# A change to a kernel

A Trainium2 kernel in Tile. Each change is traced through the code before it is run; then its result is given, and at the end why.

## The inputs

From the reference program:

~~~python
D_MODEL = 1024
BATCH = 1
SEQ = 512
DEPTH = 1
CHUNK = 64
GMLP_GROUPS = 8
GMLP_GROUP_DIM = 64
GMLP_WIDTH = GMLP_GROUPS * GMLP_GROUP_DIM
GMLP_BLOCK = 128
DIFF_HEADS = 8
DIFF_QK_DIM = 64
DIFF_V_DIM = 2 * DIFF_QK_DIM
DIFF_QK_WIDTH = DIFF_HEADS * 2 * DIFF_QK_DIM
DIFF_WIDTH = DIFF_HEADS * DIFF_V_DIM
Q_BLOCK = 128
N_GROUPS = 4
EXPERTS_PER_GROUP = 8
N_EXPERTS = N_GROUPS * EXPERTS_PER_GROUP
EXPERT_TOPK = 2
EXPERT_HIDDEN = 512
DISPATCH_BLOCK = 256
ALPHA = (2.0 * DEPTH) ** 0.25
BETA = (8.0 * DEPTH) ** -0.25
LN_EPS = 1e-5
RMS_EPS = 1e-5
OFF_U = 0
OFF_V = OFF_U + GMLP_WIDTH
OFF_Q = OFF_V + GMLP_WIDTH
OFF_K = OFF_Q + DIFF_QK_WIDTH
OFF_VAL = OFF_K + DIFF_QK_WIDTH
OFF_GA = OFF_VAL + DIFF_WIDTH
OFF_GB = OFF_GA + D_MODEL
IN_WIDTH = OFF_GB + D_MODEL
kernel_name = 'hybrid_gmlp_diffattn_hmoe_deepnorm'
~~~

The reference program's inputs, by name, type and shape:

~~~text
x: float32 [1, 512, 1024]
w_in: float32 [1, 1024, 6144]
b_in: float32 [1, 6144]
sg_ln_g: float32 [1, 512]
sg_ln_b: float32 [1, 512]
sg_w: float32 [1, 8, 128, 128]
sg_b: float32 [1, 8, 128]
w_branch_a: float32 [1, 512, 1024]
lam_q1: float32 [1, 64]
lam_k1: float32 [1, 64]
lam_q2: float32 [1, 64]
lam_k2: float32 [1, 64]
subln_g: float32 [1, 128]
w_branch_b: float32 [1, 1024, 1024]
w_out: float32 [1, 1024, 1024]
ln1_g: float32 [1, 1024]
ln1_b: float32 [1, 1024]
w_group: float32 [1, 1024, 4]
b_group: float32 [1, 4]
w_expert: float32 [1, 1024, 32]
b_expert: float32 [1, 32]
w_gate: float32 [1, 32, 1024, 512]
w_up: float32 [1, 32, 1024, 512]
w_down: float32 [1, 32, 512, 1024]
ln2_g: float32 [1, 1024]
ln2_b: float32 [1, 1024]
~~~

## The kernel

This version passes the check below. Parts that the changes do not touch are left out, as marked.

~~~python
import math
from contextlib import ExitStack
import concourse.bass as bass
import concourse.tile as tile
from concourse import mybir
from concourse.bass import ds
from concourse._compat import with_exitstack
F32 = mybir.dt.float32
F32R = mybir.dt.float32r
BF = mybir.dt.bfloat16
F16 = mybir.dt.float16
I32 = mybir.dt.int32
U32 = mybir.dt.uint32
AF = mybir.ActivationFunctionType
OP = mybir.AluOpType
AX = mybir.AxisListType.X
PS = bass.MemoryType.PSUM
T = 512
D = 1024
NT = 4
HEADS = 8
E = 32
FF = 512
CAP = 64
ALPHA = 2.0 ** 0.25
# ... lines 26 to 32 stand in the diff
def dram(ap, offset, dims):
    return bass.AP(tensor=ap.tensor, offset=ap.offset + offset, ap=dims)
@with_exitstack
def hybrid_block(ctx: ExitStack, tc: tile.TileContext, x, w_in, b_in, sg_ln_g, sg_ln_b, sg_w, sg_b,
                 w_branch_a, lam_q1, lam_k1, lam_q2, lam_k2, subln_g, w_branch_b, w_out,
                 ln1_g, ln1_b, w_group, b_group, w_expert, b_expert, w_gate, w_up, w_down,
# ... lines 39 to 41 left out
    V, S, G, P = nc.vector, nc.scalar, nc.gpsimd, nc.tensor
    psum = ctx.enter_context(tc.tile_pool(name="psum", bufs=1, space=PS))
    def bank(tag):
        return psum.tile([128, 512], F32, name="ps_" + tag, tag=tag, bufs=4)
# ... lines 46 to 48 left out
    const = ctx.enter_context(tc.tile_pool(name="const", bufs=1, side="left"))
    ident = const.tile([128, 128], F32, name="ident")
    G.memset(ident, 0.0)
    G.affine_select(out=ident, in_=ident, pattern=[[-1, 128]], compare_op=OP.not_equal, fill=1.0,
                    base=0, channel_multiplier=1)
    eps_c = const.tile([128, 1], F32, name="eps_c")
    G.memset(eps_c, EPS)
    def bcast(pool, src, off, n, name, **kw):
# ... lines 57 to 65 stand in the diff
    def slot(tag, dtype=F32, shape=(128, 4, 512)):
        pool = big
        if tag in ("Z0", "Z1", "E0"):
            pool = late
        elif tag in ("E1", "E2"):
            pool = late2
        elif tag in ("E3", "E4"):
            pool = late3
        elif tag[0] == "S":
            pool = sTp
        elif tag[0] == "F":
            pool = rx
        return pool.tile(list(shape), dtype, name="s" + tag, tag=tag)
# ... lines 79 to 86 left out
    def split(src, hi, lo):
        S.copy(hi, src)
        V.tensor_sub(lo, src, hi.bitcast(F32))
# ... lines 90 to 92 left out
    def wload(parts):
        raw = big.tile([128, 2, 512], F32, name="wraw", tag="raw", bufs=2)
        c = 0
        for src, row0, ld, col0, n in parts:
            nc.sync.dma_start(raw[:, :, c:c + n], dram(src, row0 * ld + col0, [[ld, 128], [128 * ld, 2], [1, n]]))
            c += n
        return raw
    def wsplit(raw, nsplit=3):
        w = slot(f"W{wcount[0] % nsplit}", F32R, [128, 2] + list(raw.shape[1:]))
# ... lines 102 to 105 left out
        P.matmul(o, lhsT=lh, rhs=rh, start=first, stop=False)
        P.matmul(o, lhsT=lh, rhs=rl, start=False, stop=False)
        P.matmul(o, lhsT=ll, rhs=rh, start=False, stop=last)
# ... lines 109 to 111 left out
    X = [slot(f"X{i}", F32R) for i in range(4)]
# ... lines 113 to 119 left out
    def transpose_x(d, xs):
        pt = bank("w")
# ... lines 122 to 135 left out
    G.iota(dist, pattern=[[-1, 512]], base=384, channel_multiplier=1, allow_small_or_imprecise_dtypes=True)
# ... lines 137 to 159 left out
    for i, src in enumerate((lam_q1, lam_k1, lam_q2, lam_k2)):
        G.dma_start(lq[:, i, :], dram(src, 0, [[0, 128], [1, 64]]))
    def lambda_value():
        lscr, lsum, lexp = lbuf[:, 256:320], lbuf[:, 320:322], lbuf[:, 322:324]
        for i in range(2):
            V.scalar_tensor_tensor(lscr, lq[:, 2 * i], 1.0, lq[:, 2 * i + 1], op0=OP.mult, op1=OP.mult,
                                   accum_out=lsum[:, i:i + 1])
# ... lines 167 to 173 left out
    for part in (1, 0):
# ... lines 175 to 208 left out
    def start_qk(acc, xs):
# ... lines 210 to 222 left out
        cs = [slice(c * 128, (c + 1) * 128) for c in range(4)]
        for kk in range(2):
# ... lines 225 to 237 left out
    def project_qk(u):
        acc = [bank("acc") for _ in range(4)]
        xs = {}
        for k2 in range(4):
# ... lines 242 to 253 left out
            for c in range(4):
                for kk in range(2):
                    k = 2 * k2 + kk
                    cs = slice(c * 128, (c + 1) * 128)
# ... lines 258 to 264 left out
    def take_qk(u, c, ps):
# ... lines 266 to 272 left out
        S.activation(hi, ps, AF.Identity, bias=b)
# ... lines 274 to 276 left out
        else:
            for i in range(2):
                rows = slice(64 * i, 64 * i + 64)
# ... lines 280 to 287 left out
        for dst, src in moves:
# ... lines 289 to 319 left out
    def head_steps(base, h, QS, K1, K2, vh, vl, at_once=False):
# ... lines 321 to 336 left out
        def exps(qt):
            for c in range(2):
                j = qt * 2 + c
                S.activation(ee[qt][c], ee[qt][c], AF.Exp, bias=small["nmx"][:, j:j + 1], scale=-1.0,
                             accum_out=small["sm"][:, j:j + 1])
# ... lines 342 to 351 left out
        def transposed(g):
            pt = bank("w")
# ... lines 354 to 394 left out
    def mean_squares(o32):
        pm = bank("w")
        for r in range(2):
# ... lines 398 to 400 left out
            for c in range(4):
                P.matmul(pm[32 * c:32 * c + 32, :], lhsT=strip[:, r], rhs=sq[c], start=r == 0, stop=r == 1,
                         skip_group_check=True)
        return pm
    def sublayer_norm(o32, pm):
# ... lines 406 to 410 left out
        G.iota(hw[:, 0].rearrange("p (r c) n -> p r c n", r=2), pattern=[[1, 2], [32, 4], [0, 128]], base=0,
               channel_multiplier=-1, allow_small_or_imprecise_dtypes=True)
# ... lines 413 to 496 left out
    for g in range(2):
        pt = bank("w")
# ... lines 499 to 523 left out
    for g in range(8):
        pm = bank("w")
        gs = slice(g * 64, (g + 1) * 64)
        po = pm[:, :256].rearrange("p (n c) -> p n c", n=4)
        mm3(po, wsT[g // 4][0][:, g % 4], wsT[g // 4][1][:, g % 4], vvh[:, :, gs], vvl[:, :, gs], True, True)
        V.scalar_tensor_tensor(vv[:, :, gs], po, bs[:, g:g + 1], uu[:, :, gs], op0=OP.add, op1=OP.mult)
    for f in range(4):
        pt = bank("w")
        for t in range(NT):
            P.transpose(pt[:, t * 128:(t + 1) * 128], vv[:, t, f * 128:(f + 1) * 128], ident)
        split(pt, *zT[f])
# ... lines 535 to 542 left out
    h = [hp.tile([128, D], F32, name=f"h{t}") for t in range(NT)]
    sTp = mkpool(ctx, "sTp", "left")
    S_ = [slot(f"S{i}", F32R) for i in range(4)]
    sT = [(S_[f // 2][:, 2 * (f % 2)], S_[f // 2][:, 2 * (f % 2) + 1]) for f in range(8)]
    slot("E1")
    slot("E2")
# ... lines 549 to 555 left out
    def big4(i, name, shape=(128, 2, T)):
        return (rp1 if i else rp0).tile(list(shape), F32, name=name, tag=f"t{i}")
    big4(0, "part")
    LA = rq.tile([128, NT, 40], F32, name="LA")
    M8 = rq.tile([128, NT, 2, 8], F32, name="M8")
    wb = rq.tile([128, NT, E], F32, name="wb")
    gx = rq.tile([128, NT, 8], F32, name="gx")
    gw = rq.tile([128, 3, NT], F32, name="gw")
    G.memset(LA, -BIG)
    AHEAD = 21
    ring = ["E0", "E1", "E2", "O0", "O1", "O2", "O3", "Z0", "Z1", "X0", "X1", "X2", "X3", "S0", "S1"]
    chunks, loaded = {}, set()
    def ring_at(i):
# ... lines 569 to 602 stand in the diff
            if tag == "raw":
                held[tag] = [big.tile([128, 2, 512], F32, name="craw", tag="raw", bufs=2) for _ in range(2)]
            elif tag == "F1":
                held[tag] = [slot(tag, F32, (128, 2, 512))]
            else:
                c = whole[tag] = slot(tag, F32, (128, 2, 2, 512))
                held[tag] = [c[:, kk] for kk in range(2)]
        return held[tag]
    def load_half(i, kk):
        if (i, kk) not in loaded:
            loaded.add((i, kk))
            if i not in chunks:
                chunks[i] = [None, None]
            if i == 1:
                chunks[i][kk] = halves(("F1", "raw")[kk])[kk]
            else:
# ... lines 619 to 625 stand in the diff
                loaded.update(((i, 0), (i, 1)))
# ... lines 627 to 640 stand in the diff
            front += [(w_in, k2 * 256, 6144, OFF_GB + 512, 512) for k2 in range(4)]
        front += [(w_branch_b, k2 * 256, 1024, n * 512, 512) for k2 in range(4)]
        front += [(w_branch_a, k2 * 256, 1024, n * 512, 512) for k2 in range(2)]
        front += [(w_in, k2 * 256, 6144, OFF_GA + n * 512, 512) for k2 in range(4)]
    w_out0 = len(front)
    front += [(w_out, (v % 4) * 256, 1024, (v // 4) * 512, 512) for v in range(8)]
    raws, units = {}, {}
    def front_load(i):
        if i < len(front):
            raws[i] = wload([front[i]])
            c = i - w_out0 + 10
            if 5 <= c < 15:
                load_chunks(c, c + 1)
# ... lines 654 to 665 left out
    desc = const.tile([128, 32], F32, name="desc")
    G.iota(desc, pattern=[[-1, 32]], base=32, channel_multiplier=0, allow_small_or_imprecise_dtypes=True)
    eid = const.tile([128, E], F32, name="eid")
    G.iota(eid, pattern=[[1, E]], base=0, channel_multiplier=0, allow_small_or_imprecise_dtypes=True)
    grp = const.tile([128, E], F32, name="grp")
    G.iota(grp.rearrange("p (g e) -> p g e", g=4), pattern=[[1, 4], [0, 8]], base=0, channel_multiplier=0,
           allow_small_or_imprecise_dtypes=True)
    io1 = const.tile([128, CAP], F32, name="io1")
    G.iota(io1, pattern=[[1, CAP]], base=1, channel_multiplier=0, allow_small_or_imprecise_dtypes=True)
    ones_b = const.tile([128, 128], BF, name="ones_b")
    G.memset(ones_b, 1.0)
    tri = const.tile([128, 128], BF, name="tri")
    G.affine_select(out=tri, in_=ones_b, pattern=[[1, 128]], compare_op=OP.is_gt, fill=0.0, base=0,
                    channel_multiplier=-1)
# ... lines 680 to 690 stand in the diff
    nc.sync.dma_start(wr[:, :, 0:32], dram(w_expert, 0, [[32, 128], [128 * 32, 8], [1, 32]]))
    tmp = big4(2, "tmp")[:, 0]
    gbr, ones_f, br = tmp[0:16, 0:128], tmp[:, 128:256], tmp[:, 256:292]
    G.dma_start(gbr[0:8], dram(ln1_g, 0, [[128, 8], [1, 128]]))
    G.dma_start(gbr[8:16], dram(ln1_b, 0, [[128, 8], [1, 128]]))
    G.dma_start(br[:, 32:36], dram(b_group, 0, [[0, 128], [1, 4]]))
    G.dma_start(br[:, 0:32], dram(b_expert, 0, [[0, 128], [1, 32]]))
    G.memset(ones_f, 1.0)
    rc_ = rq.tile([128, 36], F32, name="rc")
    gbx = const.tile([128, 3, 8], F32, name="gbx")
    gbc = rq.tile([128, 2, 8], F32, name="gbc")
    for i, src in ((0, ln1_g), (2, ln1_b)):
        G.dma_start(gbx[:, i], dram(src, 0, [[4, 128], [512, 2], [1, 4]]))
    def fold_router():
        pgb = bank("w")
        P.transpose(pgb[:, :16], gbr, ident[:16, :16])
        V.tensor_copy(gbc, pgb[:, 0:16].rearrange("p (a b) -> p a b", a=2))
        V.tensor_scalar(gbx[:, 1], gbx[:, 0], 1.0 / HSCALE, None, op0=OP.mult)
        V.tensor_tensor(wr[:, :, 36:72], wr[:, :, 0:36], gbc[:, 1, :, None].to_broadcast([128, 8, 36]), op=OP.mult)
        V.tensor_tensor(wr[:, :, 0:36], wr[:, :, 0:36], gbc[:, 0, :, None].to_broadcast([128, 8, 36]), op=OP.mult)
    def router_sums():
# ... lines 712 to 716 left out
        V.scalar_tensor_tensor(wc, psc[:, None, 0:36].to_broadcast([128, 8, 36]), -1.0 / D, wc, op0=OP.mult, op1=OP.add)
    def fm_product(us, rhs, tag, done=None, between={}):
        acc = [bank(tag) for _ in range(4)]
        for k2, u in enumerate(us):
            hi, lo = u if isinstance(u, tuple) else front_unit(u)
            for c in range(4):
                cs = slice(c * 128, (c + 1) * 128)
                for kk in range(2):
                    k = 2 * k2 + kk
# ... lines 726 to 732 left out
    def branches(n, between):
        part = [big4(c, f"part{c}") for c in range(2)]
        pc = [part[c // 2][:, c % 2] for c in range(4)]
        at = 11 * n
# ... lines 737 to 759 left out
    first = branches(0, {(0, 1): fold_router, (1, 1): router_sums})
# ... lines 761 to 780 left out
        for i, src in enumerate((ln1_g, ln1_b)):
# ... lines 782 to 786 left out
        for kk in range(2):
# ... lines 788 to 791 left out
        V.scalar_tensor_tensor(hn, hn, ALPHA, acc[t], op0=OP.mult, op1=OP.add)
    def stats(n, t):
        V.bn_stats(st1[t][:, n], h[t][:, n * 512:(n + 1) * 512])
    def transposes(n, t):
        pt = bank("acc")
        for i in range(4):
            P.transpose(pt[:, i * 128:(i + 1) * 128], h[t][:, n * 512 + i * 128:n * 512 + (i + 1) * 128], ident)
        if n:
            hT = rx.tile([128, 4, 128], F32, name="hT1")
        else:
            if t % 2 == 0:
                hTs[t // 2] = big4(0, "hT", (128, 2, 4, 128))
            hT = hTs[t // 2][:, t % 2]
        S.copy(hT, pt.rearrange("p (a b) -> p a b", a=4))
        return hT
    def logits_mm(n, t):
        pl = bank("acc")
        if n:
            P.matmul(pl[:, :36], lhsT=ident, rhs=LA[:, t, :36], start=True, stop=False)
# ... lines 811 to 816 left out
    def choose(t, pl, rstd):
        L, m8, o1 = LA[:, t], M8[:, t], O1[:, t]
        V.scalar_tensor_tensor(L[:, :36], pl[:, :36], rstd, rc_, op0=OP.mult, op1=OP.add)
        if "L" in dbg:
            nc.sync.dma_start(dbg["L"][t], L[:, :36])
        i8 = rq.tile([128, 2, 8], U32, name="i8", bufs=2)
        M = rq.tile([128, E], F32, name="M", bufs=2)
        V.max(out=m8[:, 0], in_=L[:, 32:40])
        V.max_index(out=i8[:, 0], in_max=m8[:, 0], in_values=L[:, 32:40])
        V.tensor_scalar(M, grp, i8[:, 0, 0:1], -BIG, op0=OP.not_equal, op1=OP.mult)
        V.tensor_add(M, M, L[:, 0:32])
        V.max(out=m8[:, 1], in_=M)
        V.max_index(out=i8[:, 1], in_max=m8[:, 1], in_values=M)
        V.tensor_scalar(o1, eid, i8[:, 1, 0:1], None, op0=OP.is_equal)
        V.scalar_tensor_tensor(sel[:, t], eid, i8[:, 1, 1:2], o1, op0=OP.is_equal, op1=OP.add)
    def rank_mm(t):
        pr = bank("acc")
        for s in range(t):
            P.matmul(pr[:, :E], lhsT=ones_b, rhs=sel[:, s], start=s == 0, stop=False)
        P.matmul(pr[:, :E], lhsT=tri, rhs=sel[:, t], start=t == 0, stop=True)
        return pr
    def rank(t, pr):
        V.scalar_tensor_tensor(RS[:, t], pr[:, :E], 1.0, sel[:, t], op0=OP.add, op1=OP.mult)
        V.tensor_tensor(oh0[:, t].rearrange("p (e s) -> p e s", e=2), io1[:, None, :].to_broadcast([128, 2, CAP]),
                        RS[:, t, 0:2, None].to_broadcast([128, 2, CAP]), op=OP.is_equal)
# ... lines 842 to 858 stand in the diff
        V.tensor_tensor(gx[:, :, 0:4], LA[:, :, 32:36], M8[:, :, 0, 0:1].to_broadcast([128, NT, 4]), op=OP.subtract)
        V.tensor_sub(gx[:, :, 4:5], M8[:, :, 1, 1:2], M8[:, :, 1, 0:1])
        S.activation(gx[:, :, 0:5], gx[:, :, 0:5], AF.Exp)
        S.activation(warm, eps_c, AF.Silu)
    def gate_weights():
        gs, w1, w2 = [gw[:, i] for i in range(3)]
        V.tensor_reduce(gs, gx[:, :, 0:4], axis=AX, op=OP.add)
        ex = gx[:, :, 4]
        V.scalar_tensor_tensor(w1, ex, 1.0, gs, op0=OP.add, op1=OP.mult)
        V.reciprocal(w1, w1)
        V.tensor_mul(w2, w1, ex)
        V.tensor_sub(wb, sel, O1)
# ... lines 871 to 883 stand in the diff
        V.bn_aggr(mvs[t], st1[t])
        rstds[t] = rq.tile([128, 1], F32, name="l1rstd", bufs=2)
        S.activation(rstds[t], mvs[t][:, 1:2], AF.Sqrt, bias=eps_c)
    def inverse1(t):
        V.reciprocal(rstds[t], rstds[t])
    def norm1(t):
        nb = rq.tile([128, 1], F32, name="l1nb", bufs=2)
        V.tensor_scalar(nb, mvs[t][:, 0:1], rstds[t], -1.0, op0=OP.mult, op1=OP.mult)
        S.activation(h[t], h[t], AF.Identity, bias=nb, scale=rstds[t])
    with tc.manual_schedule():
        S.activation(warm, eps_c, AF.Sqrt)
        load_chunks(0, 1)
# ... lines 896 to 914 left out
        load_chunks(15, 17)
        load_half(1, 1)
        load_lgb(0)
        load_chunks(17, 18)
# ... lines 919 to 921 left out
        for t in range(NT):
# ... lines 923 to 934 left out
            if t == 2:
                oh0 = rx.tile([128, NT, CAP * 2], F32, name="oh0")
# ... lines 937 to 941 left out
        load_chunks(18, 22)
        t = NT - 1
        pg = [bank("w"), bank("w")]
        hT1[t] = transposes(1, t)
        norm1(t)
        gather0_mm(pg, 0)
# ... lines 948 to 950 left out
        gather0_mm(pg, 1)
        gather0_mm(pg, 2, range(4))
        rank_of(t)
        gather0_mm(pg, 2, range(4, 8))
        gather0_mm(pg, 3)
        xe = evacuate(pg, True)
# ... lines 957 to 974 stand in the diff
        gate_weights()
    assert len(ring) + 1 == AHEAD
    p4.close()
    late3 = mkpool(ctx, "late3", "right")
    slot("E3")
    slot("E4")
    mw = mkpool(ctx, "mw", "left")
    HS = [late3.tile([128, 4, D], F16, name=f"hs{i}", tag=f"E{3 + i}") for i in range(2)]
    hs = {}
    y = h
    for tag in ("ohi", "olo"):
        mw.tile([128, 512], F32, name=tag, tag=tag)
    for i in range(2):
        mw.tile([128, NT, 2, CAP], F16, name="oh", tag="oh", bufs=2)
    def part_block(v, d):
        return v[:, d % 4 * 256 + d // 4 * 128:d % 4 * 256 + d // 4 * 128 + 128]
    def split_h(t):
# ... lines 992 to 994 left out
        S.activation(ha, hp, AF.Copy, scale=HSCALE)
        V.scalar_tensor_tensor(hb, hp, HSCALE, ha, op0=OP.mult, op1=OP.subtract)
    load_lgb(1)
    def scale_h(eng, t, n):
        cs = slice(n * 512, (n + 1) * 512)
# ... lines 1000 to 1008 stand in the diff
            for t in range(NT):
                for j in range(2):
                    P.matmul(pg[d // 4][:, (d % 4) * 128:(d % 4 + 1) * 128], lhsT=part_block(hs[t][j], d),
                             rhs=ohf[:, t], start=d % 4 == 0 and t == 0 and j == 0, stop=t == NT - 1 and j == 1,
# ... lines 1013 to 1025 stand in the diff
        V.tensor_scalar(ohT, tok1, tid, None, op0=OP.is_equal)
        return ohT
    def glu(pg, pu, scale=1.0 / WSCALE):
        sl = mw.tile([128, FF], F32, name="sl", tag="olo")
        S.activation(sl, pg, AF.Silu)
        V.scalar_tensor_tensor(sl, sl, scale, pu, op0=OP.mult, op1=OP.mult)
        return sl
    def glu_transpose(sl, tag="w", hT=None, wide=True):
        pt = bank(tag)
        for f in range(4):
            P.transpose(pt[:, f * 128:(f + 1) * 128], sl[:, f::4] if wide else sl[:, f * 128:(f + 1) * 128], ident)
        if hT is None:
            hT = mv.tile([128, 4, 128], F32, name="hT", tag="xh")
        S.copy(hT, pt.rearrange("p (a b) -> p a b", a=4))
        return hT
    def down_mm(p, n, hT, ks=range(4), po=None):
# ... lines 1042 to 1050 stand in the diff
        po = down_mm(p, n, hT)
        oh = mw.tile([128, 512], F32R, name="ohi", tag="ohi")
        ol = mw.tile([128, 512], F32R, name="olo", tag="olo")
        S.activation(oh, po, AF.Copy, scale=ws)
        V.scalar_tensor_tensor(ol, po, ws, oh.bitcast(F32), op0=OP.mult, op1=OP.subtract)
        return oh, ol
    def combine(p, n, ohT, oh, ol):
        pcs = [bank("w") for _ in range(NT)]
        for i, o in enumerate((oh, ol)):
            for t in range(NT):
                P.matmul(pcs[t], lhsT=ohT[:, t * 128:(t + 1) * 128], rhs=o, start=i == 0, stop=i == 1)
        for t in range(NT):
            yn = y[t][:, n * 512:(n + 1) * 512]
# ... lines 1064 to 1078 stand in the diff
                        V.scalar_tensor_tensor(scr, desc, ecur, wov[:, t], op0=OP.is_equal, op1=OP.mult, accum_out=wc)
                        pgu = [bank("acc"), bank("acc")]
                        for d2 in range(2):
                            hx = mw.tile([128, 4, 128], F32, name="hx", tag="ohi")
                            pt = bank("w")
                            for i in range(4):
                                d = 4 * d2 + i
                                for j in range(2):
                                    P.matmul(pt[:, i * 128:(i + 1) * 128], lhsT=part_block(hs[t][j], d),
                                             rhs=identb, start=i == 0 and j == 0, stop=j == 1, skip_group_check=True)
                            for i in range(4):
                                d = 4 * d2 + i
                                V.tensor_scalar(hx[:, i], pt[:, i * 128:(i + 1) * 128], gbx[:, 1, d:d + 1],
                                                gbx[:, 2, d:d + 1], op0=OP.mult, op1=OP.add)
                            for i in range(4):
                                k = 4 * d2 + i
                                for src, o in ((w_gate, pgu[0]), (w_up, pgu[1])):
# ... lines 1096 to 1102 stand in the diff
                        aT = glu_transpose(glu(*pgu, 1.0), hT=mv.tile([128, 4, 128], F32, name="aT", tag="ohT"),
                                           wide=False)
                        for n in range(2):
                            po = bank("acc")
                            for k in range(4):
# ... lines 1108 to 1114 stand in the diff
                            yn = y[t][:, n * 512:(n + 1) * 512]
                            V.scalar_tensor_tensor(yn, po, wc, yn, op0=OP.mult, op1=OP.add)
# ... lines 1117 to 1132 stand in the diff
    def row_parts(row, hi, lo):
        split(row, hi, lo)
        return hi, lo
    def spread(parts, pb, **kw):
        for i in range(2):
            P.matmul(pb, lhsT=ones_r, rhs=parts[i], start=i == 0, stop=i == 1 and not kw, **kw)
    pc = []
    def y_banks():
        pc.extend(bank("w") for _ in range(NT))
        return lambda t: P.matmul(pc[t], lhsT=ident, rhs=y[t][:, 512:], start=True, stop=False, skip_group_check=True)
    def pair(p, gu, ohf, nxt):
        tid, ws = slot_info(p, ohf)
# ... lines 1145 to 1163 stand in the diff
            for t in range(NT):
                scale_h(V, t, 1)
            load_chunks(11 + AHEAD, 12 + AHEAD)
        combine(p, 1, ohT, *o1)
        nx2 = one_hot(p + 2) if p + 2 < NP else None
        if p != OVERFLOW_AFTER:
            gu = gate_up(p + 1, xe, y_banks() if p == NP - 3 else None)
        return gu, nxt, nx2, xe
    def last_pairs(gu, ohf, nxt):
        G.memset(ones_r.bitcast(F32), 1.0)
# ... lines 1174 to 1180 stand in the diff
        for n in range(2):
            v = slot(spare[n], F32R)
            ov[pp[0], n], ov[pp[1], n] = (v[:, 0], v[:, 1]), (v[:, 2], v[:, 3])
        hot = slot(spare[2], F32R)
        hTs = slot(spare[3])
        parts = {}
        for j in range(4):
            places = (ov[pp[j // 2], 0][j % 2], ov[pp[j // 2], 1][j % 2]) if j < 3 else (hot[:, 2], hot[:, 3])
            parts[j] = row_parts(l2[j // 2][0:1, j % 2], *[v[0:1] for v in places])
        ohT, ws, hT = {}, {}, {}
        def expand(p, gu, ohf, filler=()):
            tid, ws[p] = slot_info(p, ohf, "acc")
            sl = glu(*gu)
            for f in filler[:1]:
                f()
            i = p - pp[0]
            hT[p] = glu_transpose(sl, "acc", hTs[:, i].rearrange("p (a b) -> p a b", a=4), wide=False)
            for f in filler[1:]:
                f()
            ohT[p] = hot[:, i]
            V.tensor_scalar(ohT[p], tok1, tid, None, op0=OP.is_equal)
        def split_out(p, n, po, cs):
            oh, ol = [v[:, cs] for v in ov[p, n]]
            S.activation(oh, po[:, cs], AF.Copy, scale=ws[p])
            V.scalar_tensor_tensor(ol, po[:, cs], ws[p], oh.bitcast(F32), op0=OP.mult, op1=OP.subtract)
        pg = []
        def gather_half(d):
            pg.append(bank("acc"))
            gather_mm(pg, nxt, d, d + 4)
        expand(pp[0], gu, ohf, (lambda: gather_half(0), lambda: gather_half(4)))
        xe = evacuate(pg)
        for j in range(3):
            pb = bank("acc")
            spread(parts[j], pb)
            S.copy(l2[j // 2][:, j % 2], pb)
        gu = gate_up(pp[1], xe)
        S.activation(warm2, eps_c, AF.Silu)
        first = down_mm(pp[0], 0, hT[pp[0]], range(1))
# ... lines 1219 to 1227 left out
        def combine1(p, cs, hs=range(2), stop=False):
# ... lines 1229 to 1232 left out
        def columns(po, m):
            p = pp[1]
            cs = slice(m * 128, (m + 1) * 128)
            for k in range(4):
                for j in range(2):
                    P.matmul(po[j * 64:(j + 1) * 64, cs], lhsT=hT[p][:, k, j * 64:(j + 1) * 64],
                             rhs=chunks[where[p, 10 + m // 2]][m % 2][:, j, k * 128:(k + 1) * 128],
                             start=k == 0 and m % 2 == 0, stop=k == 3, skip_group_check=True)
        a, b = pp
        most, rest = slice(0, 256), slice(256, 512)
        split_out(a, 0, down_mm(a, 0, hT[a], range(2, 4), first), full)
        po = down_mm(b, 0, hT[b], range(1))
        combine0(a, (0, 1))
        down_mm(b, 0, hT[b], range(1, 2), po)
        combine0(a, (2, 3))
        split_out(b, 0, down_mm(b, 0, hT[b], range(2, 4), po), full)
        po = down_mm(a, 1, hT[a], range(1))
        combine0(b, (0, 1))
        down_mm(a, 1, hT[a], range(1, 2), po)
        combine0(b, (2, 3))
        split_out(a, 1, down_mm(a, 1, hT[a], range(2, 4), po), full)
        for t in range(NT):
            V.bn_stats(st2[t][:, 0], y[t][:, 0:512])
        po = [bank("acc"), bank("acc")]
        columns(po[0], 0)
        combine1(a, full, (0, ))
        columns(po[0], 1)
        split_out(b, 1, po[0], most)
        combine1(a, full, (1, ))
        columns(po[1], 2)
        combine1(b, most)
        for t in range(NT):
            V.bn_stats(st2[t][:, 1], pc[t][:, most])
        columns(po[1], 3)
        split_out(b, 1, po[1], rest)
        return l2, parts[3], lambda: combine1(b, rest, stop=True)
# ... lines 1269 to 1276 stand in the diff
            V.bn_aggr(mv2[:, t], st2[t])
        def root(t):
            S.activation(sc[:, t, 0:1], mv2[:, t, 1:2], AF.Sqrt, bias=eps_c)
        def scaled(t):
            V.scalar_tensor_tensor(z[:, t], pc[t], mv2[:, t, 0:1], l2[0][:, 1], op0=OP.subtract, op1=OP.mult)
        def inverse(t):
            V.reciprocal(sc[:, t, 0:1], sc[:, t, 0:1])
        def offset(t):
            V.tensor_scalar(sc[:, t, 1:2], mv2[:, t, 0:1], sc[:, t, 0:1], -1.0, op0=OP.mult, op1=OP.mult)
        def diagonal(t):
            S.activation(diag[:, t], ident, AF.Copy, scale=sc[:, t, 0:1])
            P.matmul(pz[t], lhsT=diag[:, t], rhs=z[:, t], start=False, stop=True, skip_group_check=True)
        def store(t, n):
            cs = slice(n * 512, (n + 1) * 512)
            nc.sync.dma_start(out[0, t * 128:(t + 1) * 128, cs], y[t][:, cs])
        def first_pool(t):
            yn = y[t][:, 0:512]
            S.activation(yn, yn, AF.Identity, bias=sc[:, t, 1:2], scale=sc[:, t, 0:1])
            G.tensor_mul(yn, yn, l2[0][:, 0])
            G.tensor_add(yn, yn, l2[1][:, 0])
        def first_dve(t):
            yn = y[t][:, 0:512]
            V.scalar_tensor_tensor(yn, yn, mv2[:, t, 0:1], l2[0][:, 0], op0=OP.subtract, op1=OP.mult)
            V.scalar_tensor_tensor(yn, yn, sc[:, t, 0:1], l2[1][:, 0], op0=OP.mult, op1=OP.add)
        def second(t):
            S.copy(y[t][:, 512:], pz[t])
        def second_dve(t):
            V.scalar_tensor_tensor(y[t][:, 512:], z[:, t], sc[:, t, 0:1], pz[t], op0=OP.mult, op1=OP.add)
        def keep_warm(n):
            for i in range(n):
                P.matmul(pz[3], lhsT=zero_b, rhs=ones_b[:, None, :].to_broadcast([128, 4, 128]), start=False, stop=False,
                         skip_group_check=True)
# ... lines 1309 to 1317 left out
    with tc.manual_schedule():
        load_chunks(0, AHEAD + 7)
        ohf = one_hot(0)
# ... lines 1321 to 1324 left out
        G.iota(tok1, pattern=[[1, T]], base=1, channel_multiplier=0, allow_small_or_imprecise_dtypes=True)
        for p in range(OVERFLOW_AFTER + 1):
            gu, ohf, nxt, xe = pair(p, gu, ohf, nxt)
# ... lines 1328 to 1331 left out
    with tc.manual_schedule():
        gu = gate_up(OVERFLOW_AFTER + 1, xe)
        for p in range(OVERFLOW_AFTER + 1, NP - 2):
            gu, ohf, nxt, xe = pair(p, gu, ohf, nxt)
# ... lines 1336 to 1350 left out
    for i, (shape, dtype) in enumerate(_OUTS):
# ... lines 1352 to 1358 left out
~~~

## The check

Each version is built for the chip and then run in the instruction-level simulator with its race detector on. The run must end, and the outputs must be finite and agree with the reference within bounds. A version can fail by a data race, a semaphore race, a deadlock, NaN or inf, wrong values, a read of memory that it has not written, or a refusal by the build. The simulator fills memory that was never written with NaN and refuses most reads of bytes that still belong to an earlier tile. Tile gives a tile its slot at its first write; tiles of one tag take their slots in the order in which the code first writes them, while other ready work may be reordered; a deadlock over slots is found when the kernel is built. The race detector takes semaphore waits and drains, with what follows from them, as order. Queue order serves between TensorE's matmuls and transposes, except in the row-tile case below; on another engine it does not order a compute instruction's write after an earlier compute instruction's read, whatever the distance. It also counts as data races, when nothing orders them, two engines on one PSUM bank and 32-partition quadrant, reads included; two matmuls from different row tiles of one tiling mode into one bank and quadrant; and two Pool instructions in which different Q7 cores both read or both write the same 16 partitions, the cores being counted from each operand's start partition. A wait on an engine's compute instruction covers its earlier compute instructions. Most reads of SBUF or PSUM bytes last written under another tensor's name are refused, padding included.

## Change 1, to the kernel above

~~~diff
--- before.py
+++ after.py
@@ -26,7 +26,10 @@
 LAM_INIT = 0.8 - 0.6 * math.exp(-0.3 * 0)
 EPS = 1e-5
 BIG = 1e30
-OVERFLOW_AFTER = 12
+FIXED = 6
+PER = [2, 2, 2, 4, 4, 4] + [2] * 7
+PLACE = [sum(PER[:p]) for p in range(len(PER))]
+OVERFLOW_AFTER = 4
 HSCALE, WSCALE = 2.0 ** 10, 2.0 ** 14
 SCRATCH = 1024
 OFF_Q, OFF_K, OFF_VAL, OFF_GA, OFF_GB = 1024, 2048, 3072, 4096, 5120
@@ -57,9 +60,9 @@
         t = pool.tile([128, n], F32, name=name, **kw)
         G.dma_start(t, dram(src, off, [[0, 128], [1, n]]))
         return t
-    RS = const.tile([128, NT, E], F32, name="RS")
+    RW = const.tile([128, NT, 2, E], F32, name="RW")
+    RS, Wm = RW[:, :, 0], RW[:, :, 1]
     O1 = const.tile([128, NT, E], F32, name="O1")
-    Wm = const.tile([128, NT, E], F32, name="Wm")
     def mkpool(stack, name, side):
         return stack.enter_context(tc.tile_pool(name=name, bufs=1, side=side, reuse_waits="tile"))
     big = mkpool(ctx, "big", "right")
@@ -569,34 +572,54 @@
         if i < 22:
             return ring[i - 2]
         return (ring[:10] + ["raw"] + ring[10:])[(i - 22) % AHEAD]
-    NP = E // 2
-    order = [(p, c) for p in range(NP - 2) for c in range(12)]
+    NP = len(PER)
+    order = [(p, c) for p in range(NP - 2) for c in range(6 * PER[p])]
     for cs in ((0, 8), (8, 10), (10, 12)):
         order += [(p, c) for p in (NP - 2, NP - 1) for c in range(*cs)]
     where = {pc: i for i, pc in enumerate(order)}
     def wide(i):
         p, c = order[i]
-        return c < 8 or p < NP - 2
+        return p > 0 and (c < 4 * PER[p] or p < NP - 2)
+    ids = {}
+    def expert(place):
+        if place < FIXED:
+            return slice(place, place + 1)
+        if place not in ids:
+            ids[place] = nc.values_load(
+                cnti[0:1, E + 1 + place:E + 2 + place], engines=[mybir.EngineType.SP], min_val=0, max_val=E - 1,
+                skip_runtime_bounds_check_because="a sum of a one-hot column's products with 0 to 31")
+        return ds(ids[place], 1)
     def chunk_load(dst, i, kk):
         p, c = order[i]
+        n = PER[p]
         if wide(i):
-            e, part = 2 * p + c % 2, c // 2 % 2
-            src = w_down if c >= 8 else (w_gate, w_up)[c // 4]
+            e, part = expert(PLACE[p] + c % n), c // n % 2
+            src = w_down if c >= 4 * n else (w_gate, w_up)[c // (2 * n)]
             dst = dst.rearrange("p k a b -> p (k a b)" if kk is None else "p a b -> p (a b)")
             run = dst.shape[1]
-            at = e * D * FF + (2048 if c >= 8 else 512 * FF) * part + (run * kk if kk else 0)
-            nc.sync.dma_start(dst, dram(src, at, [[4096 if c >= 8 else 2048, 128], [1, run]]))
+            at = run * kk if kk else 0
+            if c >= 4 * n:
+                rows, at = slice(0, FF), at + 2048 * part
+            else:
+                rows = slice(512 * part, 512 * part + 512)
+            nc.sync.dma_start(dst, src[0][e, rows, :].rearrange("o (p i) f -> p (o i f)", i=4)[:, at:at + run])
             return
-        if p < NP - 1 or c < 10:
-            src = dram(w_down, (2 * p * FF + 256 * (c % 2) + 128 * kk) * D + 512 * ((c - 8) // 2),
-                       [[D, 128], [FF * D, 2], [1, 512]])
+        if c < 8:
+            nc.sync.dma_start(dst, dram((w_gate, w_up)[c // 4], (2 * p * D + 256 * (c % 4) + 128 * kk) * FF,
+                                        [[FF, 128], [D * FF, 2], [1, FF]]))
+        elif p == 0:
+            nc.sync.dma_start(dst, dram(w_down, (2 * p * FF + 256 * (c % 2) + 128 * kk) * D + 512 * ((c - 8) // 2),
+                                        [[D, 128], [FF * D, 2], [1, 512]]))
         else:
             for j in range(2):
-                nc.sync.dma_start(dst[:, j].rearrange("p (k c) -> p k c", k=4),
-                                  dram(w_down, (2 * p + j) * FF * D + 512 + 256 * (c - 10) + 128 * kk,
-                                       [[D, 128], [128 * D, 4], [1, 128]]))
-            return
-        nc.sync.dma_start(dst, src)
+                w = w_down[0][expert(PLACE[p] + j)]
+                if p < NP - 1 or c < 10:
+                    r, f = 256 * (c % 2) + 128 * kk, 512 * ((c - 8) // 2)
+                    nc.sync.dma_start(dst[:, j], w[:, r:r + 128, f:f + 512].rearrange("o p f -> p (o f)"))
+                else:
+                    f = 512 + 256 * (c - 10) + 128 * kk
+                    nc.sync.dma_start(dst[:, j].rearrange("p (k c) -> p k c", k=4),
+                                      w[:, :, f:f + 128].rearrange("o (k p) f -> p (o k) f", p=128))
     held, whole = {}, {}
     def halves(tag):
         if tag not in held:
@@ -619,7 +642,7 @@
                 chunks[i][kk] = halves(ring_at(i) if i else "F0")[kk]
             chunk_load(chunks[i][kk], i, kk)
     def load_chunks(i0, i1):
-        for i in range(i0, min(i1, 12 * (E // 2))):
+        for i in range(i0, min(i1, len(order))):
             tag = ring_at(i) if i else "F0"
             if i != 1 and tag != "raw" and wide(i) and i not in chunks:
                 chunks[i] = halves(tag)
@@ -627,14 +650,15 @@
                 chunk_load(whole[tag], i, None)
             for kk in range(2):
                 load_half(i, kk)
-    def chunk(p, r, j, k):
-        if r < 8:
-            return chunks[where[p, r + 2 * (k // 4) + j]][k % 4 // 2][:, k % 2]
+    def chunk(p, m, j, k):
+        n = PER[p]
+        if p == 0:
+            return chunks[where[p, 4 * m + k // 2 if m < 2 else 8 + 2 * (m - 2) + k // 2]][k % 2][:, j]
+        if m < 2:
+            return chunks[where[p, (2 * m + k // 4) * n + j]][k % 4 // 2][:, k % 2]
         if p < NP - 2:
-            return chunks[where[p, 8 + 2 * (k // 2) + j]][k % 2][:, (r - 8) // 2]
-        return chunks[where[p, r + k // 2]][k % 2][:, j]
-    def block(v, d):
-        return v[:, d // 4 * 512 + d % 4:d // 4 * 512 + 512:4]
+            return chunks[where[p, (4 + k // 2) * n + j]][k % 2][:, m - 2]
+        return chunks[where[p, 4 + 2 * m + k // 2]][k % 2][:, j]
     front = [(w_in, k2 * 256, 6144, OFF_GB, 512) for k2 in range(3, 4)]
     for n in range(2):
         if n:
@@ -680,11 +704,15 @@
     sel = const.tile([128, NT, E], BF, name="sel")
     identb = const.tile([128, 128], F16, name="identb")
     V.tensor_copy(identb, ident)
-    aux = const.tile([128, NT, E // 2, 8], F16, name="aux")
+    tno = const.tile([128, NT, 2], F16, name="tno")
     for t in range(NT):
-        G.memset(aux[:, t, :, 1], float(128 * t))
-    G.iota(aux[:, :, :, 0], pattern=[[0, NT], [0, E // 2]], base=1, channel_multiplier=1,
-           allow_small_or_imprecise_dtypes=True)
+        G.memset(tno[:, t, 1:2], float(128 * t))
+    G.iota(tno[:, :, 0], pattern=[[0, NT]], base=1, channel_multiplier=1, allow_small_or_imprecise_dtypes=True)
+    W3 = const.tile([128, NT, E, 3], F16, name="W3")
+    cap = const.tile([128, E], F32, name="cap")
+    for p, n in enumerate(PER):
+        G.memset(cap[:, PLACE[p]:PLACE[p] + n], float(128 // n))
+    cnti = const.tile([1, 2 * E + 1], I32, name="cnti")
     wr = rz.tile([128, 8, 72], F32, name="wr")
     G.memset(wr, 0.0)
     nc.sync.dma_start(wr[:, :, 32:36], dram(w_group, 0, [[4, 128], [512, 8], [1, 4]]))
@@ -842,17 +870,17 @@
     def evacuate(pg, first=False):
         shape = (128, 8, 128)
         xe = big4(0, "xe", shape) if first else mv.tile(list(shape), F32, name="xe", tag="xh")
-        for d in (2, 3, 0, 1, 4, 5, 6, 7) if first else range(8):
+        for d in (3, 4, 0, 5, 1, 6, 2, 7) if first else range(8):
             src = pg[d // 4][:, (d % 4) * 128:(d % 4 + 1) * 128]
-            g, b = gbx[:, 0 if first else 1, d:d + 1], gbx[:, 2, d:d + 1]
-            if d % 2 == 0 if first else d < 4:
+            g, b = [v[:, d:d + 1] for v in ((gbc[:, 0], gbc[:, 1]) if first else (gbx[:, 1], gbx[:, 2]))]
+            if d < 4:
                 S.activation(xe[:, d], src, AF.Identity, bias=b, scale=g)
             else:
                 V.tensor_scalar(xe[:, d], src, g, b, op0=OP.mult, op1=OP.add)
         return xe
     def gather0_mm(pg, t, ds=range(8)):
         for d in ds:
-            P.matmul(pg[d // 4][:, (d % 4) * 128:(d % 4 + 1) * 128], lhsT=block(h[t], d),
+            P.matmul(pg[d // 4][:, (d % 4) * 128:(d % 4 + 1) * 128], lhsT=h[t][:, d * 128:(d + 1) * 128],
                      rhs=oh0[:, t], start=d % 4 == 0 and t == 0, stop=t == NT - 1,
                      skip_group_check=True)
     def gate_exps():
@@ -871,13 +899,14 @@
         V.tensor_mul(wb, wb, w2[:, :, None].to_broadcast([128, NT, E]))
         V.tensor_mul(O1, O1, w1[:, :, None].to_broadcast([128, NT, E]))
         V.tensor_add(Wm, O1, wb)
-        flat = lambda v: v.rearrange("p t e -> p (t e)")
-        ax = aux.rearrange("p t q j -> p (t q) j")[:, :, 2:8].rearrange("p q (e j) -> p q e j", j=3)
-        wv, rv = [flat(v).rearrange("p (q e) -> p q e", e=2) for v in (Wm, wb)]
-        V.tensor_scalar(ax[:, :, :, 0], wv, WSCALE, None, op0=OP.mult)
-        V.scalar_tensor_tensor(rv, wv, WSCALE, ax[:, :, :, 0], op0=OP.mult, op1=OP.subtract)
-        V.tensor_copy(ax[:, :, :, 1], rv)
-        V.tensor_sub(ax[:, :, :, 2], rv, ax[:, :, :, 1])
+        weight_parts(slice(0, FIXED), wb)
+    def weight_parts(places, rest):
+        w, r = Wm[:, :, places], rest[:, :, places]
+        a, b, c = [W3[:, :, places, i] for i in range(3)]
+        V.tensor_scalar(a, w, WSCALE, None, op0=OP.mult)
+        V.scalar_tensor_tensor(r, w, WSCALE, a, op0=OP.mult, op1=OP.subtract)
+        V.tensor_copy(b, r)
+        V.tensor_sub(c, r, b)
     mvs, rstds = {}, {}
     def aggregate1(t):
         mvs[t] = rq.tile([128, 2], F32, name="l1mv", bufs=2)
@@ -957,18 +986,20 @@
         gate_exps()
     def gate_up(p, xe, filler=None):
         pg, pu = bank("acc"), bank("acc")
-        for o, base in ((pg, 0), (pu, 4)):
-            ks = range(8) if p or base else (2, 3, 0, 1, 4, 5, 6, 7)
+        n = PER[p]
+        w = 128 // n
+        for m, o in enumerate((pg, pu)):
+            ks = range(8) if p or m else (3, 4, 5, 0, 1, 6, 2, 7)
             for k in ks:
-                if filler and base and k % 2:
+                if filler and m and k % 2:
                     filler(k // 2)
-                for j in range(2):
-                    P.matmul(o[j * 64:(j + 1) * 64, :], lhsT=xe[:, k, j * 64:(j + 1) * 64],
-                             rhs=chunk(p, base, j, k), start=k == ks[0], stop=k == ks[-1],
+                for j in range(n):
+                    P.matmul(o[j * w:(j + 1) * w, :], lhsT=xe[:, k, j * w:(j + 1) * w],
+                             rhs=chunk(p, m, j, k), start=k == ks[0], stop=k == ks[-1],
                              skip_group_check=True)
         if p:
-            done = where[p, 7] + 1
-            load_chunks(done - 8 + AHEAD, done + AHEAD)
+            done = where[p, 4 * n - 1] + 1
+            load_chunks(done - 4 * n + AHEAD, done + AHEAD)
         return pg, pu
     with tc.manual_schedule():
         gu = gate_up(0, xe)
@@ -1000,9 +1031,11 @@
         eng.scalar_tensor_tensor(y[t][:, cs], h[t][:, cs], ALPHA, lgb[n][:, 0], op0=OP.mult, op1=OP.mult)
         eng.scalar_tensor_tensor(y[t][:, cs], lgb[n][:, 1], ALPHA, y[t][:, cs], op0=OP.mult, op1=OP.add)
     def one_hot(p):
-        oh = mw.tile([128, NT, 2, CAP], F16, name="oh", tag="oh", bufs=2)
-        V.tensor_tensor(oh, io1[:, None, None, :].to_broadcast([128, NT, 2, CAP]),
-                        RS[:, :, 2 * p:2 * p + 2, None].to_broadcast([128, NT, 2, CAP]), op=OP.is_equal)
+        n = PER[p]
+        shape = [128, NT, n, 128 // n]
+        oh = mw.tile(shape, F16, name="oh", tag="oh", bufs=2)
+        V.tensor_tensor(oh, io1[:, None, None, :128 // n].to_broadcast(shape),
+                        RS[:, :, PLACE[p]:PLACE[p] + n, None].to_broadcast(shape), op=OP.is_equal)
         return oh.rearrange("p t e s -> p t (e s)")
     def gather_mm(pg, ohf, d0, d1):
         for d in range(d0, d1):
@@ -1013,13 +1046,19 @@
                              skip_group_check=True)
     def slot_info(p, ohf, tag="w"):
         pi = bank(tag)
+        n = PER[p]
+        w = 128 // n
         for t in range(NT):
-            P.matmul(pi[:, :8], lhsT=ohf[:, t], rhs=aux[:, t, p], start=t == 0, stop=t == NT - 1)
+            P.matmul(pi[:, :2], lhsT=ohf[:, t], rhs=tno[:, t], start=t == 0, stop=t == NT - 1, skip_group_check=True)
+            P.matmul(pi[:, 2:2 + 3 * n], lhsT=ohf[:, t],
+                     rhs=W3[:, t, PLACE[p]:PLACE[p] + n].rearrange("p e j -> p (e j)"), start=False, stop=t == NT - 1,
+                     skip_group_check=True)
         tid = mw.tile([128, 1], F32, name="tid", bufs=2)
         ws = mw.tile([128, 1], F32, name="ws", bufs=2)
         V.tensor_reduce(tid, pi[:, 0:2], axis=AX, op=OP.add)
-        V.tensor_reduce(ws[0:64], pi[0:64, 2:5], axis=AX, op=OP.add)
-        V.tensor_reduce(ws[64:128], pi[64:128, 5:8], axis=AX, op=OP.add)
+        for j in range(n):
+            rows = slice(j * w, (j + 1) * w)
+            V.tensor_reduce(ws[rows], pi[rows, 2 + 3 * j:5 + 3 * j], axis=AX, op=OP.add)
         return tid, ws
     def token_hot(tid):
         ohT = mv.tile([128, T], F32R, name="ohT", tag="ohT")
@@ -1042,9 +1081,10 @@
         if po is None:
             po = bank("acc")
         for k in ks:
-            for j in range(2):
-                P.matmul(po[j * 64:(j + 1) * 64, :], lhsT=hT[:, k, j * 64:(j + 1) * 64],
-                         rhs=chunk(p, 8 + 2 * n, j, k), start=k == 0, stop=k == 3,
+            w = 128 // PER[p]
+            for j in range(PER[p]):
+                P.matmul(po[j * w:(j + 1) * w, :], lhsT=hT[:, k, j * w:(j + 1) * w],
+                         rhs=chunk(p, 2 + n, j, k), start=k == 0, stop=k == 3,
                          skip_group_check=True)
         return po
     def down(p, n, hT, ws):
@@ -1064,15 +1104,19 @@
             V.tensor_add(yn, yn, pcs[t])
     def overflow():
         mx = nc.values_load(cnti[0:1, E:E + 1], min_val=0, max_val=T)
-        with tc.If(mx > CAP):
+        with tc.If(mx > 0):
             wov = O1
-            V.scalar_tensor_tensor(wov, RS, float(CAP), Wm, op0=OP.is_gt, op1=OP.mult)
+            for t in range(NT):
+                V.tensor_tensor(wov[:, t], RS[:, t], cap, op=OP.is_gt)
+                V.tensor_mul(wov[:, t], wov[:, t], Wm[:, t])
             ecur = mw.tile([128, 1], F32, name="ecur")
             V.memset(ecur, float(E + 1))
             with tc.For_i(0, E, 1) as e:
                 V.tensor_scalar(ecur, ecur, -1.0, None, op0=OP.add)
                 ce = nc.values_load(cnti[0:1, ds(e, 1)], min_val=0, max_val=T)
-                with tc.If(ce > CAP):
+                with tc.If(ce > 0):
+                    x = nc.values_load(cnti[0:1, ds(e + (E + 1), 1)], engines=[mybir.EngineType.Pool], min_val=0,
+                                       max_val=E - 1)
                     for t in range(NT):
                         wc = mw.tile([128, 1], F32, name="wc")
                         scr = mw.tile([128, E], F32, name="oscr")
@@ -1096,7 +1140,7 @@
                                     for c in range(2):
                                         cs = slice(c * 256, (c + 1) * 256)
                                         w = mw.tile([128, 1, 256], F32, name="ow")
-                                        G.dma_start(w, src[0][ds(e, 1), :, cs]
+                                        G.dma_start(w, src[0][ds(x, 1), :, cs]
                                                     .rearrange("o (n p i) f -> n i p o f", n=2, i=4)[k // 4][k % 4])
                                         P.matmul(o[:, cs], lhsT=hx[:, i], rhs=w[:, 0],
                                                  start=k == 0 and c == 0, stop=k == 7, skip_group_check=True)
@@ -1108,7 +1152,7 @@
                                 for c in range(2):
                                     cs = slice(n * 512 + c * 256, n * 512 + (c + 1) * 256)
                                     w = mw.tile([128, 1, 256], F32, name="ow")
-                                    G.dma_start(w, w_down[0][ds(e, 1), k * 128:(k + 1) * 128, cs]
+                                    G.dma_start(w, w_down[0][ds(x, 1), k * 128:(k + 1) * 128, cs]
                                                       .rearrange("o p f -> p o f"))
                                     P.matmul(po[:, c * 256:(c + 1) * 256], lhsT=aT[:, k], rhs=w[:, 0],
                                              start=k == 0 and c == 0, stop=k == 3, skip_group_check=True)
@@ -1117,16 +1161,54 @@
     st2 = [mw.tile([128, 3, 6], F32, name=f"st2{t}") for t in range(NT)]
     ones_r = mw.tile([1, 128], F32R, name="ones_r")
     zero_b = mw.tile([128, 128], BF, name="zero_b")
-    cnti = const.tile([1, E + 1], I32, name="cnti")
-    def counts():
+    perm = mw.tile([64, 2, E], F32, name="perm")
+    keys = mw.tile([64, E], F32, name="keys")
+    col = mw.tile([64, 4], F32, name="col")
+    def sort_experts():
+        G.memset(perm, 0.0)
+        G.iota(col[0:32, 0:1], pattern=[[0, 1]], base=0, channel_multiplier=1, allow_small_or_imprecise_dtypes=True)
         pn = bank("w")
         for t in range(NT):
-            P.matmul(pn[:32, :E], lhsT=ones_b[:, :32], rhs=sel[:, t], start=t == 0, stop=t == NT - 1)
-        V.tensor_copy(cnti[:, :E], pn[0:1, :E])
-        V.tensor_reduce(cnti[:, E:E + 1], pn[0:1, :E], axis=AX, op=OP.max)
+            P.matmul(pn[:64, :E], lhsT=ones_b[:, :64], rhs=sel[:, t], start=t == 0, stop=t == NT - 1)
+        pt = bank("w")
+        for t in range(NT):
+            P.transpose(pt[0:64, t * 128:(t + 1) * 128], RW[:, t].rearrange("p a e -> p (a e)"), ident)
+        rwT = mw.tile([128, 512], F32, name="rwT", tag="ohi")
+        S.copy(rwT[0:64], pt[0:64])
+        scr = mw.tile([128, E], F32, name="oscr")
+        V.scalar_tensor_tensor(keys, pn[:64, :E], 32.0, eid[0:64], op0=OP.mult, op1=OP.add)
+        V.tensor_scalar(keys[:, 0:FIXED], eid[0:64, 0:FIXED], -64.0, None, op0=OP.add)
+        for i in (0, 32):
+            v = slice(i, i + 32)
+            V.scalar_tensor_tensor(scr[v], keys[v], 1.0, ident[v, v], op0=OP.mult, op1=OP.mult,
+                                   accum_out=col[v, 2:3])
+        V.scalar_tensor_tensor(scr[0:32], pn[0:32, :E], 1.0, ident[0:32, 0:32], op0=OP.mult, op1=OP.mult,
+                               accum_out=col[0:32, 1:2])
+        V.scalar_tensor_tensor(scr[0:64], keys, col[:, 2:3], ones_b[0:64, 0:E], op0=OP.is_lt, op1=OP.mult,
+                               accum_out=col[:, 3:4])
+        for i in range(2):
+            v = slice(32 * i, 32 * i + 32)
+            V.tensor_scalar(perm[v, i], eid[v], col[v, 3:4], None, op0=OP.is_equal)
+        return rwT
+    def order_experts(rwT):
+        pq = bank("w")
+        for i in range(2):
+            P.matmul(pq[0:1, 256 + E * i:256 + E * i + E], lhsT=col[0:32, i:i + 1], rhs=perm[0:32, 0], start=i == 0,
+                     stop=True, skip_group_check=True)
+        for t in range(NT):
+            P.matmul(pq[:, 64 * t:64 * t + 64], lhsT=rwT[0:64, t * 128:(t + 1) * 128],
+                     rhs=perm.rearrange("p a e -> p (a e)"), start=False, stop=True, skip_group_check=True)
+        V.tensor_copy(cnti[:, E + 1:], pq[0:1, 256:256 + E])
+        over = mw.tile([128, E], F32, name="over", tag="oscr")
+        V.tensor_tensor(over[0:1], pq[0:1, 256 + E:256 + 2 * E], cap[0:1], op=OP.is_gt)
+        V.tensor_copy(cnti[:, :E], over[0:1])
+        V.tensor_reduce(cnti[:, E:E + 1], over[0:1], axis=AX, op=OP.max)
+        V.tensor_copy(RW.rearrange("p t a e -> p (t a) e")[:, :, FIXED:],
+                      pq[:, 0:256].rearrange("p (q e) -> p q e", e=E)[:, :, FIXED:])
+        weight_parts(slice(FIXED, E), O1)
     warm2 = mw.tile([128, 1], F32, name="warm2")
     def ln2_params():
-        l2 = halves(ring_at(12 * NP))
+        l2 = halves(ring_at(len(order)))
         for i, src in enumerate((ln2_g, ln2_b)):
             G.dma_start(l2[i][0:1], dram(src, 0, [[0, 1], [512, 2], [1, 512]]))
         return l2
@@ -1145,19 +1227,21 @@
         sl = glu(*gu)
         pg = [bank("acc"), bank("acc")]
         gather_mm(pg, nxt, 0, 2)
-        hT = glu_transpose(sl)
+        hT = glu_transpose(sl, wide=p > 0)
         ohT = token_hot(tid)
-        if p == 1:
-            counts()
+        if p == 0:
+            rwT = sort_experts()
         if p == 0:
             for t in range(NT):
                 scale_h(V, t, 0)
         gather_mm(pg, nxt, 2, 4)
         o0 = down(p, 0, hT, ws)
+        if p == 0:
+            order_experts(rwT)
         gather_mm(pg, nxt, 4, 6)
         combine(p, 0, ohT, *o0)
         o1 = down(p, 1, hT, ws)
-        load_chunks(12 * p + 7 + AHEAD, 12 * (p + 1) + AHEAD - (p == 0))
+        load_chunks(where[p, 4 * PER[p] - 1] + AHEAD, where[p + 1, 0] + AHEAD - (p == 0))
         gather_mm(pg, nxt, 6, 8)
         xe = evacuate(pg)
         if p == 0:
@@ -1174,7 +1258,7 @@
         G.memset(zero_b, 0.0)
         pp = (NP - 2, NP - 1)
         l2 = ln2_params()
-        spare = [ring_at(12 * NP + i) for i in range(1, 5)]
+        spare = [ring_at(len(order) + i) for i in range(1, 5)]
         for tag in spare:
             held.pop(tag, None)
         ov = {}
@@ -1269,8 +1353,8 @@
     def finish(l2, shift, combine_rest):
         mv2 = mw.tile([128, NT, 2], F32, name="mv2")
         sc = mw.tile([128, NT, 2], F32, name="sc")
-        z = slot(ring_at(12 * NP + 5))
-        diag = slot(ring_at(12 * NP + 6), F32, (128, 16, 128))
+        z = slot(ring_at(len(order) + 5))
+        diag = slot(ring_at(len(order) + 6), F32, (128, 16, 128))
         pz = [bank("acc") for _ in range(NT)]
         def last_stats(t):
             V.bn_stats(st2[t][:, 2], pc[t][:, 256:])
~~~

### Trace

1. The diff, in order:
- Constants: PER per pair, PLACE, FIXED=6, OVERFLOW_AFTER 4.
- RS and Wm become views of `RW` [128,4,2,32].
- NP=13; `order` holds 6*PER[p] chunks per pair; `wide` excludes p=0.
- `expert()` loads an SP register from `cnti`; `chunk_load` and `chunk` are reindexed; `block` is dropped.
- `aux` becomes `tno` and `W3`; new `cap` and `cnti` [1,65].
- `evacuate`/`gather0_mm` use contiguous blocks for pair 0.
- `weight_parts` is split out.
- `gate_up`, `one_hot`, `slot_info` and `down_mm` take n experts of w=128//n rows.
- Overflow goes through places and `x`.
- `counts` becomes `sort_experts` and `order_experts`, with new tiles `perm`, `keys`, `col` and PSUM tiles pn, pt, pq under tag "w".
- Load indices use `where` and `len(order)`.

2. Sizes. PER sums to 6+12+14 = 32, so PLACE covers all 32. PER[0..2] gives places 0 to 5, equal to FIXED. `order` has 6*32 = 192 chunks, the old 12*16. The tail of 6 names past `len(order)` lands on the same ring positions.

3. Are experts read before `cnti` exists? The first loads reach index 27. Pair 0 adds `where[0,7]+21` = 28 up to 31, then index 32. Chunks 0 to 35 belong to pairs 0, 1 and 2, which are fixed. gate_up(1) has done=20 and loads 33 to 40; 36 upward need ids. `order_experts` was traced earlier, inside pair 0, so `cnti[:, E+1:]` is written first. Closed.

4. Ring for n=4. Pair 3 starts at 36, and gate_up uses 36 to 51. Then done=52, loading 57 to 72, which reuses 36 to 51. Pair loads then run from 51+21=72 to 60+21=81 exclusive, reusing 51 to 59 after both downs. Chunk 72 is already in `loaded`. Consistent.

5. Weight layout. A gate chunk takes 512 rows as `(p i) f` with i=4, 2048 floats per partition, matching [2,2,512]. `chunk` picks i=k%4, half k//4. Down takes 512 rows, 4096 floats per partition, `at` 2048*part; rows 4p+i match `sl[:, f::4]`. Pair 0 uses contiguous rows: `h[t][:, d*128...]`, `wide=p > 0`, and 256-row chunks. In `evacuate`, `gbc` holds g and b by contiguous block. Closed.

6. Matmul tiles for n=4: outputs start at 0, 32, 64 and 96, all with K=128, so only column tiles differ. Each j starts its own quadrant. In `slot_info` the first matmul at t=0 has M=128 and start, clearing the whole bank; the W3 matmul finds clear bits. It writes 3n columns from 2: for p=0, columns 2 to 7. The reductions read 2+3j to 4+3j. Right.

7. `sort_experts`. keys = 32*count+eid are distinct; fixed ones are eid-64, lowest. `col[:,3]` counts smaller keys, a rank. `ident[v, v]` works on quadrants 0 and 1, and two-input operands start in the same quadrant. `col[0:32,0]` comes from iota, `col[0:32,1]` and `col[0:64,2]` from accumulators, and `perm` from memset then two diagonal blocks. `rwT[0:64]` is written before it is read. All is covered. Ranks rise with load, so place 6 is the least loaded non-fixed expert.

8. `order_experts`, bits of pq. The first matmul is `pq[0:1, 256...]` with `start=i == 0`, M=1. The Trainium skill's page on PSUM says such a matmul clears has_written only on the quadrants it writes, here partitions 0 to 31. The next four are `pq[:, 64 * t:64 * t + 64]` with `start=False`, M=128. What clears partitions 32 to 127? Nothing in this function does. Could the check clear the bank across all partitions? In `gate_up`, j=1 starts after j=0 in the same bank at k=ks[0], and j=0 then accumulates. A clear across partitions would destroy j=0's first product, yet the passing kernel relies on this. So the clear is limited to the written quadrants.

9. Which bits remain in pq's bank? Tag "w" has 4 slots. In pair 0 the order is pi (slot_info), pt (glu_transpose), pn, pt (sort), pq. The fifth tile takes pi's slot under rotation. pi's start at t=0 cleared all quadrants, and afterwards columns 0 to 7 were set. So in partitions 32 to 127, columns 0 to 7 accumulate on pi's contents; other columns overwrite. Any other slot would hold a transpose or pn.

10. Does columns 0 to 7 matter? pq column 64t+32a+e: columns 0 to 7 are t=0, RS, places 0 to 7. The copy back takes `[:, :, FIXED:]`, so columns 6 and 7 of q=0 are kept. Those of pi hold expert 1's second and third weight parts, `b` and `c` of `weight_parts`, for the token in each slot row. Rows 64 upward are expert 1's slots; where occupied, `b` is an fp16 rounding residual of a weight times 2^14, a few units at most, usually fractional. For a token in partitions 64 upward of block 0 assigned to place 6, RS becomes rank+b. `one_hot(3)` compares it with integers by `is_equal` and misses. The token loses that expert's output; the overflow test RS > cap does not catch it. Place 7 gets `c`, small but often nonzero, with the same effect. With about 32 occupied rows and about 20 of 512 tokens per light expert, roughly two tokens are expected to be hit; the values stay finite.

11. Row tiles in pq. K=32 and K=64 matmuls both start at row 0, so they are not different row tiles of one mode. The cnti ids and counts come from quadrant 0, columns 256 to 319, which are cleared; they are sound.

12. Remaining. `x` is loaded on Pool from `e + (E+1)`, inside 65 entries. `weight_parts(slice(FIXED, E), O1)` overwrites O1 as scratch; `wov = O1` is rewritten later on DVE. How many SP registers the cached ids can hold is not decided by the printed lines.

13. Weighing. The build, ring and data ordering hold in the printed lines. The missing clear on partitions 32 to 127 of pq is present on every schedule; the damage depends on which tokens light experts took. An accumulate on an earlier tile's bytes might instead be refused as a foreign read, but pq's later DVE reads follow its own writes. Expected: finite outputs with a few tokens lacking an expert's contribution.

Verdict before the run: it gives wrong values (chance of passing: 27 in 100).

### Result

The version read memory that it had not written, or went out of bounds.

~~~text
RuntimeError: Attempt to read data for psum tensor ps_w_4494 (id: 237) accessed memory that's potentially conflicting with
  - ps_w_4390 (line 48, id: 230)
~~~

## Trying a fix

Steps 8 and 9 found this fault: `ps_w_4494`, id 237, is `pq`, and `ps_w_4390`, id 230, is pair 0's `pi`. Seven PSUM tiles later, `pq` takes that slot. Its `start=False` products add onto `pi`'s columns 0 to 7 in partitions 32 to 127, which no M=1 start clears.

~~~diff
--- before.py
+++ after.py
@@ -1193,10 +1193,10 @@
     def order_experts(rwT):
         pq = bank("w")
-        for i in range(2):
-            P.matmul(pq[0:1, 256 + E * i:256 + E * i + E], lhsT=col[0:32, i:i + 1], rhs=perm[0:32, 0], start=i == 0,
-                     stop=True, skip_group_check=True)
         for t in range(NT):
             P.matmul(pq[:, 64 * t:64 * t + 64], lhsT=rwT[0:64, t * 128:(t + 1) * 128],
-                     rhs=perm.rearrange("p a e -> p (a e)"), start=False, stop=True, skip_group_check=True)
+                     rhs=perm.rearrange("p a e -> p (a e)"), start=t == 0, stop=True, skip_group_check=True)
+        for i in range(2):
+            P.matmul(pq[0:1, 256 + E * i:256 + E * i + E], lhsT=col[0:32, i:i + 1], rhs=perm[0:32, 0], start=False,
+                     stop=True, skip_group_check=True)
         V.tensor_copy(cnti[:, E + 1:], pq[0:1, 256:256 + E])
         over = mw.tile([128, E], F32, name="over", tag="oscr")
~~~

The first product now has M=128 and `start`, so it clears the bank's bits in all four quadrants. The other five name disjoint columns and overwrite. Operands, results, space and bank count stay the same, and the manual schedule should keep the TensorE order. The risk lies in what the refusal hid: the register-addressed loads, the four-expert pairs and the overflow path have not yet been exercised to the end. Chance of passing: 80 in 100.

The patched version passed the check.

The pass confirms that a start over all four quadrants of `pq` is enough, and the register-addressed loads, which the refusal had hidden, now run; the patched version was not run on a chip. The patch cures the fault and gives up no part of the change: only the TensorE order of six products, and which of them has `start`, differ. A separate `bank("w")` for the one-row products, with `start=t == 0` in `pq`, would be another place to mend.

## Why change 1 failed

The deciding rule is from the Trainium skill's page on PSUM: a starting matmul clears written-bits over its bank, but only in the quadrants it writes; a later one without `start` adds wherever a bit is still set. Before the change, `counts` kept all its products on the same 32 partitions of its own bank, so its start covered them.

By the same page a chip would add silently: columns 6 and 7 are copied back into `RW`, so the block-0 ranks of places 6 and 7 would be corrupted wherever `pi` held a nonzero value there (not run).

The trace in hindsight. Steps 8 and 9 reached the cause. Step 13 then chose the wrong outcome with "pq's later DVE reads follow its own writes". It assumed that only the Vector reads could be refused. An accumulating matmul itself reads its destination, and the check's text says that bytes last written under another tensor's name are refused. That comes at t=0, before any value is compared.

Step 10 is too narrow about the damage. Rows 32 to 63 can also be nonzero, for tokens that chose both experts 0 and 1. An integer-valued residual could also match a slot falsely, and rank plus residual may exceed the cap, so "does not catch it" is too flat. The patched version's pass showed no second fault.

To carry over. When several matmuls share a fresh PSUM tile, check that every quadrant of its bank that a `start=False` matmul touches was first written by a matmul with `start`. If one was not, and its old bits may be set, treat the accumulate itself as a read of the slot's former tile.
